# Hybrid SSD and attention mixer followed by a routed mixture of experts

A Trainium2 kernel in raw Bass, and a series of changes to it. Each change is traced through the code, then its result is given.

The mixer normalizes and modulates 512 tokens, runs the projections, the state-space and attention branches, and adds the merged result to `h`; each engine has its own block and semaphores order them. The mixture of experts writes the normalized tokens to `norm_d`, builds one token list per expert in `list_d`, and reads those lists back into `lists`. An expert loop then runs `count` groups of `U = 4` blocks: the sync engine loads the weights of slot `u` into `gu_w` and `dn_w`, and GpSimd gathers up to 128 token rows into `xs`. The tensor, scalar and vector engines compute the block into `ys[:, u, :]`, and GpSimd scatters it to `rows_d`. Per-slot semaphores (`w_in`, `gathered`, `scattered`) and block counters (`xT_ready`, `hid_done`, `y_ready`, `y_act`, `y_dve`) order the slots from one group to the next.

## The inputs

The reference program's inputs, by name, type and shape:

~~~text
x: float32 [1, 512, 1024]
c: float32 [1, 1024]
ada_w: float32 [1, 1024, 6144]
ada_b: float32 [1, 6144]
norm1_g: float32 [1, 1024]
w_in: float32 [1, 1024, 6160]
conv_w: float32 [1, 4, 1536]
conv_b: float32 [1, 1536]
dt_bias: float32 [1, 16]
a_log: float32 [1, 16]
d_skip: float32 [1, 16]
ssd_norm_g: float32 [1, 1024]
attn_sinks: float32 [1, 16]
w_branch_ssd: float32 [1, 1024, 1024]
w_branch_attn: float32 [1, 1024, 1024]
w_out: float32 [1, 1024, 1024]
norm2_g: float32 [1, 1024]
router_w: float32 [1, 1024, 64]
router_bias: float32 [1, 64]
exp_w_gate: float32 [1, 64, 1024, 256]
exp_w_up: float32 [1, 64, 1024, 256]
exp_w_down: float32 [1, 64, 256, 1024]
sh_w_gate: float32 [1, 1024, 256]
sh_w_up: float32 [1, 1024, 256]
sh_w_down: float32 [1, 256, 1024]
final_g: float32 [1024]
~~~

## The kernel

This version passes the check below. Parts that the changes do not touch are left out, as marked.

~~~python
from contextlib import ExitStack
import concourse.bass as bass
from concourse import mybir
ALU = mybir.AluOpType
ACT = mybir.ActivationFunctionType
AX = mybir.AxisListType
F32 = mybir.dt.float32
U32 = mybir.dt.uint32
I32 = mybir.dt.int32
P = 128
SEQ = 512
D = 1024
T = SEQ // P
KC = D // P
EPS = 1e-6
HEADS = 16
HD = 64
GROUPS = 2
HG = HEADS // GROUPS
STATE = 128
XBC = D + 2 * GROUPS * STATE
NXBC = XBC // P
TAPS = 4
KV = 4
CHUNK = 64
NCH = SEQ // CHUNK
PAIRS = HEADS // 2
BANK = 512
OFF_Z = 0
OFF_XBC = D
OFF_DT = OFF_XBC + XBC
OFF_Q = OFF_DT + HEADS
OFF_K = OFF_Q + D
OFF_V = OFF_K + KV * HD
OFF_G = OFF_V + KV * HD
NE = 64
TOPK = 6
RGROUPS = 8
TOPG = 4
FF = 256
ROUTE_SCALE = 2.5
WB = 256
RING = 4
def mixer(nc, a, keep):
# ... lines 45 to 59 left out
    BLK_Z = XBC // WB
    BLK_Q = BLK_Z + D // WB
    BLK_K = BLK_Q + D // WB
    BLK_V = BLK_K + 1
    BLK_M = BLK_V + 1
    BLK_OUT = BLK_M + 4 * (D // WB)
    JOB_DT = 0
    JOB_XBC = 1
    JOB_Z = JOB_XBC + NXBC
    JOB_Q = JOB_Z + T * (D // WB)
    JOB_K = JOB_Q + PAIRS
    JOB_V = JOB_K + 2
    JOBS = JOB_V + T
    fills = iter(range(JOB_Q, JOBS))
    FILL = [[next(fills) for _ in range(2 if g in (0, 9) else 1)] for g in range(3 * T)]
    NVEC = 15
    NLATE = 4 * KC
    with ExitStack() as ctx:
        def sb(name, shape):
            return ctx.enter_context(nc.sbuf_tensor(name, shape, F32))
        def sem(name):
            return ctx.enter_context(nc.semaphore(name))
# ... lines 82 to 113 left out
        ps = ctx.enter_context(nc.psum_tensor("ps", [P, 8, BANK], F32))
        def flat(ap):
            return ap.rearrange("p a b -> p (a b)")
        xn = u = h
# ... lines 118 to 134 left out
        silc = small[:, 24:32]
        dskip = small[:, 32:48]
        exarg = small[:, 48:96]
        ex = small[:, 96:144]
        def heads(ap):
            return ap.rearrange("p (h d) -> p h d", d=HD)
        def over(ap, n):
            return ap.unsqueeze(2).broadcast_to([ap.shape[0], ap.shape[1], n])
        uss = sb("uss", [P, GROUPS])
        urs = sb("urs", [P, GROUPS])
        w_slot = [sem(f"w_slot{i}") for i in range(RING)]
        x_in = sem("x_in")
        vec_in = sem("vec_in")
        early_in = [sem(f"early_in{i}") for i in range(KC)]
        late_in = [sem(f"late_in{i}") for i in range(4)]
        late_used = sem("late_used")
        late_scaled = sem("late_scaled")
        const_step, const = sem("const_step"), sem("const")
        mean_done, root_done = sem("mean_done"), sem("root_done")
        squares, normed = sem("squares"), sem("normed")
        sink_done = sem("sink_done")
        silc_done, early_done = sem("silc_done"), sem("early_done")
        mod_ready, mod_done = sem("mod_ready"), sem("mod_done")
        xT_ready, n1_act, n1_dve = sem("xT_ready"), sem("n1_act"), sem("n1_dve")
        dve_step = sem("dve_step")
# ... lines 160 to 166 left out
        ex_in, ex_done = sem("ex_in"), sem("ex_done")
        xdt_done, xdec_done, skip_done = sem("xdt_done"), sem("xdec_done"), sem("skip_done")
        bc_ready, seg_done, decay_done, m_done = sem("bc_ready"), sem("seg_done"), sem("decay_done"), sem("m_done")
        y_ready, y_read, state_done = sem("y_ready"), sem("y_read"), sem("state_done")
        usq_in, usq_done, u_done = sem("usq_in"), sem("usq_done"), sem("u_done")
        uT_ready, uT_done = sem("uT_ready"), sem("uT_done")
        s_ready, s_read, nmx_done, exp_done = sem("s_ready"), sem("s_read"), sem("nmx_done"), sem("exp_done")
        prob_done, pT_ready, pT_done = sem("prob_done"), sem("pT_ready"), sem("pT_done")
        att_ready, att_done = sem("att_ready"), sem("att_done")
        late_ready, late_read = sem("late_ready"), sem("late_read")
        g_ready, g_sig, g_read, merged_done = sem("g_ready"), sem("g_sig"), sem("g_read"), sem("merged_done")
        gate_b_in = sem("gate_b_in")
        xr_in, o_ready, o_read, o_step = sem("xr_in"), sem("o_ready"), sem("o_read"), sem("o_step")
        block = ctx.enter_context(nc.Block())
        def block_used(n):
            if n < BLK_Z:
                return proj_ready, JOB_XBC + 2 * (n + 1)
            if n < BLK_Q:
                return proj_ready, JOB_Z + T * (n - BLK_Z + 1)
            if n < BLK_V:
                return proj_ready, JOB_Q + 2 * (n - BLK_Q + 1)
            if n < BLK_M:
                return proj_ready, JOBS
            if n < BLK_OUT:
                return g_ready, 2 * (n - BLK_M + 1)
            return o_ready, T * (n - BLK_OUT + 1)
        @block.sync
        def _(sp):
            for t in range(T):
                sp.dma_start(xn[:, t, :], x_v[:, t, :]).then_inc(x_in, 16)
            for k in range(KC):
                sp.dma_start(early[k], ada[:, k, 0:2 * D]).then_inc(early_in[k], 16)
            for n, (w, col) in enumerate(blocks):
                if n >= RING:
                    sp.wait_ge(*block_used(n - RING))
                sp.dma_start(ring[:, n % RING, :, :], w[:, :, col:col + WB]).then_inc(w_slot[n % RING], 16)
        @block.gpsimd
        def _(pool):
            pool.memset(ident[:, :], 0.0).then_inc(const_step, 1)
            pool.memset(ones[:, :], 1.0).then_inc(const_step, 1)
            pool.memset(tri[:, :], 1.0).then_inc(const_step, 1)
            pool.memset(raw[:, :, 0:TAPS - 1], 0.0).then_inc(const_step, 1)
            pool.memset(mhalf[:, :], -0.5).then_inc(const, 1)
            pool.wait_ge(const_step, 4)
            pool.affine_select(out=ident[:, :], in_=ident[:, :], compare_op=ALU.not_equal, fill=1.0,
# ... lines 212 to 239 left out
            pool.tensor_tensor(rs, rs, mhalf[:, 0:T], ALU.pow).then_inc(root_done, 1)
            pool.wait_ge(vec_in, 16 * NVEC)
            for t in range(T):
                if t >= 1:
                    pool.wait_ge(y_read, t)
                pool.wait_ge(xtok_done, t + 1)
                pool.tensor_tensor(heads(skip), heads(u[:, t, :]), over(dskip, HD), ALU.mult).then_inc(skip_done, 1)
                if t < T - 1:
                    if t >= 1:
                        pool.wait_ge(y_ready, t)
                    pool.wait_ge(xdt_done, t + 1)
                    pool.wait_ge(ex_done, t + 1)
# ... lines 252 to 276 left out
        def _(act):
            act.dma_start(w_dt[:, :, :], w_in[:, :, OFF_DT:OFF_DT + HEADS]).then_inc(vec_in, 16)
            for dst, src in [
                (c_col, a["c"][0].rearrange("(p k) -> p k", k=KC)),
# ... lines 281 to 293 left out
            ]:
                act.dma_start(dst, src).then_inc(vec_in, 16)
            act.dma_start(g1_row[:, :], a["ada_b"][0:1, 2 * D:3 * D].broadcast_to([P, D])).then_inc(gate_b_in, 16)
            act.dma_start(g2_row[:, :], a["ada_b"][0:1, 5 * D:6 * D].broadcast_to([P, D])).then_inc(gate_b_in, 16)
            act.wait_ge(x_in, 16 * T)
            for t in range(T):
                act.activation((xdt, xdec, skip, state[:, :])[t], xn[:, t, :], ACT.Square, accum_out=sq[:, t:t + 1]).then_inc(squares, 1)
            act.wait_ge(vec_in, 16 * NVEC)
            act.activation(silc, c_col, ACT.Silu).then_inc(silc_done, 1)
            for half in range(2):
                rows = slice(64 * half, 64 * half + 64)
                act.activation(sinkc[rows, :], sinks[rows, half::2], ACT.Copy).then_inc(sink_done, 1)
            act.activation(dtb[:, 2:3], dtb[:, 1:2], ACT.Exp).then_inc(a_exp, 1)
            act.wait_ge(mod_done, 1)
            for k in range(0, KC, 2):
                act.wait_ge(xT_ready, k + 1)
                act.activation(n1T[:, k, :], ps[:, 2 + k % 4, :], ACT.Identity, bias=B1[:, k:k + 1],
                               scale=A1[:, k:k + 1]).then_inc(n1_act, 1)
# ... lines 312 to 315 left out
            def conv_silu(j):
                act.wait_ge(conv_done, j + 1)
                act.activation(xbcT[:, j, :], xbcT[:, j, :], ACT.Silu).then_inc(xbc_done, 1)
# ... lines 319 to 372 left out
            def exponentials(c):
                act.wait_ge(nmx_done, c + 1)
                s0 = CHUNK if c == 0 else 0
                for j in range(PAIRS):
                    act.activation(prob[:, c % 2, j, s0:], prob[:, c % 2, j, s0:], ACT.Exp,
                                   bias=nmx[:, c % 2, j:j + 1], accum_out=rsum[:, c % 2, j:j + 1])
                act.activation(esink[:, c % 2, :], dsink[:, c % 2, :], ACT.Exp).then_inc(exp_done, 1)
# ... lines 380 to 392 left out
            for i in range(D // WB):
# ... lines 394 to 399 left out
                if i == 1:
                    act.wait_ge(late_used, NLATE)
                    act.dma_start(h[:, :, :], x_v).then_inc(xr_in, 16)
        @block.vector
        def _(dve):
            steps = [0]
            def chain(ins):
                steps[0] += 1
                ins.then_inc(dve_step, 1)
                dve.wait_ge(dve_step, steps[0])
# ... lines 410 to 412 left out
            for t in range(T):
                dve.tensor_scalar(xn[:, t, :], xn[:, t, :], rs[:, t:t + 1], None, ALU.mult).then_inc(normed, 1)
            dve.wait_ge(silc_done, 1)
            for k in range(KC):
# ... lines 417 to 430 left out
            chain(dve.tensor_scalar(A1, A1, 1.0, None, ALU.add))
            dve.tensor_tensor(A1, A1, n1g, ALU.mult).then_inc(mod_done, 1)
            dve.wait_ge(mod_done, 1)
            for k in range(1, KC, 2):
                dve.wait_ge(xT_ready, k + 1)
                dve.tensor_scalar(n1T[:, k, :], ps[:, 2 + k % 4, :], A1[:, k:k + 1], B1[:, k:k + 1],
                                  ALU.mult, ALU.add).then_inc(n1_dve, 1)
            dve.wait_ge(a_exp, 1)
            chain(dve.tensor_scalar(dtb[:, 3:4], dtb[:, 2:3], -1.0, None, ALU.mult))
            dve.wait_ge(proj_ready, JOB_DT + 1)
            dve.tensor_scalar(dtw[0], ps[0:HEADS, JOB_DT, :], dtb[:, 0:1], None, ALU.add).then_inc(dt_biased, 1)
            dve.wait_ge(dt_exp, 1)
            e, s, s2, p, relu = dtw[2], dtw[1], dtw[3], dtw[4], dtw[5]
# ... lines 444 to 452 left out
            chain(dve.scalar_tensor_tensor(out=dtw[0], in0=p, scalar=2.0, in1=relu, op0=ALU.mult, op1=ALU.add))
            dve.tensor_scalar(dtw[1], dtw[0], dtb[:, 3:4], None, ALU.mult).then_inc(dtT_done, 1)
            dve.wait_ge(const_step, 4)
            for j in range(NXBC):
# ... lines 457 to 466 left out
                if j == 3:
                    dve.wait_ge(dtok_ready, 1)
                    dve.tensor_copy(dts[:, :, :, :].rearrange("p t a h -> p (t a h)"),
                                    ps[:, 7, 0:2 * T * HEADS]).then_inc(dtok_done, 1)
            dve.wait_ge(dtok_done, 1)
            for t in range(T):
# ... lines 473 to 526 left out
            def scores(c):
# ... lines 528 to 531 left out
                S = prob[:, c % 2, :, s0:]
# ... lines 533 to 540 left out
            def weights(c):
                s0 = CHUNK if c == 0 else 0
                dve.wait_ge(exp_done, c + 1)
                chain(dve.tensor_tensor(den[:, c % 2, :], rsum[:, c % 2, :], esink[:, c % 2, :], ALU.add))
                chain(dve.reciprocal(den[:, c % 2, :], den[:, c % 2, :]))
                dve.tensor_tensor(prob[:, c % 2, :, s0:], prob[:, c % 2, :, s0:], over(den[:, c % 2, :], P - s0),
                                  ALU.mult).then_inc(prob_done, 1)
# ... lines 548 to 574 left out
            dve.wait_ge(late_read, 1)
            dve.wait_ge(xr_in, 16)
            for n in range(T * (D // WB)):
                b, t = n // T, n % T
                cols = slice(WB * b, WB * b + WB)
                dve.wait_ge(o_ready, n + 1)
                dve.tensor_tensor(sg[4 + n % 2][:, 0:WB], ps[:, n % 8, 0:WB], g1_row[:, cols], ALU.mult)\
                    .then_inc(o_read, 1)
                dve.wait_ge(o_read, n + 1)
                dve.tensor_tensor(h[:, t, cols], h[:, t, cols], sg[4 + n % 2][:, 0:WB], ALU.add)
        @block.tensor
        def _(pe):
            pe.wait_ge(const, 3)
            pe.wait_ge(vec_in, 16 * NVEC)
            pe.transpose(ps[:, 7, 0:5 * NXBC], conv_rows[:, :], ident[0:5 * NXBC, 0:5 * NXBC]).then_inc(convT_ready, 1)
            def turn_x(k):
                for t in range(T):
                    pe.wait_ge(normed, t + 1)
                    if k >= 4 and t == 0:
                        pe.wait_ge(n1_dve if k % 2 else n1_act, k // 2 - 1)
                    ins = pe.transpose(ps[:, 2 + k % 4, P * t:P * t + P],
                                       xn[:, t, :].rearrange("p (f k) -> p k f", k=KC)[:, k, :], ident[:, :])
                ins.then_inc(xT_ready, 1)
            for k in range(4):
                turn_x(k)
# ... lines 600 to 608 left out
            def block_in(n):
                pe.wait_ge(w_slot[n % RING], 16 * (n // RING + 1))
                return ring[:, n % RING, :, :]
            def bank_for(n):
                if n >= 2:
                    pe.wait_ge(*bank_read(n - 2))
                return ps[:, n % 2, :]
            def bank_read(n):
                if n < JOB_XBC:
                    return dt_biased, 1
                if n < JOB_Z:
                    return raw_done, n - JOB_XBC + 1
                return proj_read[n % 2], (n - JOB_Z - (n - JOB_Z) % 2) // 2 + 1
            def features(n, w, lo):
                bank = bank_for(n)
                for k in range(KC):
                    ins = pe.matmul(bank, w[:, k, lo:lo + P], n1T[:, k, :], start=(k == 0), stop=(k == KC - 1))
                ins.then_inc(proj_ready, 1)
                return ins
            def tokens(n, w, t):
                bank = bank_for(n)
                for k in range(KC):
                    ins = pe.matmul(bank[:, 0:WB], n1T[:, k, P * t:P * t + P], w[:, k, :],
                                    start=(k == 0), stop=(k == KC - 1))
                ins.then_inc(proj_ready, 1)
# ... lines 634 to 652 left out
            def fill(n):
                if n < JOB_K:
                    m = n - JOB_Q
                    features(n, block_in(BLK_Q + m // 2), P * (m % 2))
                elif n < JOB_V:
                    features(n, block_in(BLK_K), P * (n - JOB_K))
                else:
                    tokens(n, block_in(BLK_V), n - JOB_V)
            def turn_tile(t):
                rows = slice(P * t, P * t + P)
                if t == 0:
                    pe.wait_ge(xbc_done, NXBC)
                    pe.wait_ge(dtok_done, 1)
                else:
# ... lines 667 to 678 left out
            def sum_rows(t):
                for g in range(GROUPS):
                    if g == 1:
                        pe.wait_ge(xtok_done, t + 1)
                    for hh in range(HG):
                        ins = pe.matmul(ps[:, (6, 2)[g] + hh // 4, P * (hh % 4):P * (hh % 4) + P],
                                        dts[:, t, 1, HG * g + hh:HG * g + hh + 1].broadcast_to([P, P]), tri[:, :],
                                        start=True, stop=True)
                    ins.then_inc(bc_ready, 1)
            def outputs(t):
# ... lines 689 to 704 left out
                if t < T - 1:
                    pe.wait_ge(xdec_done, t + 1)
                    for g in range(GROUPS):
                        ins = pe.matmul(ps[:, 2 + g, :], btok[:, P * g:P * g + P],
                                        xdec[:, BANK * g:BANK * g + BANK], start=True, stop=True)
                ins.then_inc(y_ready, 1)
            def turn_u(t):
                pe.wait_ge(u_done, t + 1)
                if t < T - 1:
                    pe.wait_ge(state_done, t + 1)
                for k in range(KC):
                    ins = pe.transpose(ps[:, 2 + k // 4, P * (k % 4):P * (k % 4) + P],
                                       u[:, t, :].rearrange("p (f k) -> p k f", k=KC)[:, k, :], ident[:, :])
                ins.then_inc(uT_ready, 1)
# ... lines 719 to 747 left out
            def turn_weights(c):
                s0 = CHUNK if c == 0 else 0
                pe.wait_ge(prob_done, c + 1)
                if c >= 1:
                    pe.wait_ge(pT_done, c)
                else:
                    pe.wait_ge(y_read, T)
                for j in range(PAIRS):
                    ins = pe.transpose(ps[0:P - s0, 6 + j // 4, P * (j % 4):P * (j % 4) + P],
                                       prob[:, c % 2, j, s0:], ident[:, :])
                ins.then_inc(pT_ready, 1)
            def values(c):
                nk = CHUNK if c == 0 else P
                v = v_even[0:nk, 0 if c == 0 else (c - 1) // 2, :] if c == 0 or c % 2 else v_odd[:, c // 2 - 1, :]
                pe.wait_ge(pT_done, c + 1)
                if c >= 2:
                    pe.wait_ge(att_done, c - 1)
                for j in range(PAIRS):
                    for half in range(2):
                        ins = pe.matmul(ps[64 * half:64 * half + 64, c % 2, CHUNK * j:CHUNK * j + CHUNK],
                                        v[:, HD * (j // 2):HD * (j // 2) + HD],
                                        turned[0:nk, j, 64 * half:64 * half + 64], start=True, stop=True)
                ins.then_inc(att_ready, 1)
# ... lines 771 to 778 left out
            for i in range(D // WB):
                for b in range(4):
                    w = block_in(BLK_M + 4 * i + b)
                    src = (n1T, uT, n1T, attT)[b]
                    for jj in range(2):
                        if i >= 1:
                            pe.wait_ge(g_read if b % 2 else g_sig, 4 * (i - 1) + 2 * (b // 2) + jj + 1)
                        for k in range(KC):
                            ins = pe.matmul(ps[:, 4 * jj + b, :], w[:, k, P * jj:P * jj + P], src[:, k, :],
# ... lines 788 to 807 left out
            for n in range(T * (D // WB)):
                b, t = n // T, n % T
                w = block_in(BLK_OUT + b)
                if n >= 8:
                    pe.wait_ge(o_read, n - 7)
                for k in range(KC):
                    ins = pe.matmul(ps[:, n % 8, 0:WB], mergedT[:, k, P * t:P * t + P], w[:, k, :],
                                    start=(k == 0), stop=(k == KC - 1))
                ins.then_inc(o_ready, 1)
def moe(nc, a, keep):
    h, g2_row, mod2 = keep["h"], keep["g2_row"], keep["mod2"]
    ident, ones, tri, mhalf = keep["ident"], keep["ones"], keep["tri"], keep["mhalf"]
    A2, B2 = mod2[:, 0, :], mod2[:, 1, :]
    U = 4
    GROUPS_OF_E = NE // U
    NROW = SEQ * TOPK
    NONE = 65536.0
# ... lines 825 to 827 left out
    norm_d = nc.dram_tensor("norm_rows", [SEQ, D], F32, kind="Internal").ap()
    list_d = nc.dram_tensor("token_lists", [SEQ * NE, 4], F32, kind="Internal").ap()
    rows_d = nc.dram_tensor("expert_rows", [NROW, D], F32, kind="Internal").ap()
    out_v = a["out"][0].rearrange("(t p) d -> p t d", p=P)
    with ExitStack() as ctx:
        def sb(name, shape, dt=F32):
            return ctx.enter_context(nc.sbuf_tensor(name, shape, dt))
        def sem(name):
            return ctx.enter_context(nc.semaphore(name))
        gu_w = sb("gu_w", [P, U, 2, KC, FF])
        dn_w = sb("dn_w", [P, U, 2, D])
        hn = sb("hn", [P, T, D])
        n2T = sb("n2T", [P, KC, SEQ])
        xs = sb("xs", [P, U, D])
        xsT = sb("xsT", [P, 2, KC, P])
        gated = sb("gated", [P, 2, FF])
        hid = sb("hid", [P, FF])
        hidT = sb("hidT", [P, 2, P])
        ys = sb("ys", [P, U, D])
        lists = sb("lists", [P, 4 * NE, 4])
        token = sb("token", [P, U], U32)
        row = sb("row", [P, U], U32)
        wgt = sb("wgt", [P, U])
        r_w = sb("r_w", [P, KC, NE])
        r_b = sb("r_b", [P, NE])
        fin_g = sb("fin_g", [P, D])
        ys_flat = ys[:, :, :].rearrange("p u d -> p (u d)")
        n = T * TOPK * NE
        oh = ys_flat[:, 0:n].rearrange("p (t k e) -> p t k e", t=T, k=TOPK)
        tmp = ys_flat[:, n:2 * n].rearrange("p (t k e) -> p t k e", t=T, k=TOPK)
        n *= 2
        score, biased, sel = (ys_flat[:, n + T * NE * i:n + T * NE * (i + 1)].rearrange("p (t e) -> p t e", t=T)
                              for i in range(3))
        top2 = ys_flat[:, n + 3 * T * NE:n + 4 * T * NE].rearrange("p (r w) -> p r w", w=8)
# ... lines 862 to 878 left out
        ps = ctx.enter_context(nc.psum_tensor("ps2", [P, 8, BANK], F32))
        shy = hn
        def flat(ap):
            return ap.rearrange("p a b -> p (a b)")
        const_step, const = sem("c2_step"), sem("c2")
        small_in, shared_in, fin_in = sem("small_in"), sem("shared_in"), sem("fin_in")
        squares2, mean2, root2, hn_done, hn_out = sem("squares2"), sem("mean2"), sem("root2"), sem("hn_done"), sem("hn_out")
        hT_ready, n2_act, n2_dve = sem("hT_ready"), sem("n2_act"), sem("n2_dve")
        log_ready, logT_done, logt_ready, score_done = sem("log_ready"), sem("logT_done"), sem("logt_ready"), sem("score_done")
        step = sem("dve_step2")
        sel_done, pos_ready, pos_read = sem("sel_done"), sem("pos_ready"), sem("pos_read")
        blank_out, pay_done, listed, lists_in, count_done = sem("blank_out"), sem("pay_done"), sem("listed"), sem("lists_in"), sem("count_done")
        sgu_ready, sgate_done, shid_done, sht_ready, shT_done, sy_ready, sy_done = (
            sem("sgu_ready"), sem("sgate_done"), sem("shid_done"), sem("sht_ready"), sem("shT_done"), sem("sy_ready"), sem("sy_done"))
        w_in = [sem(f"ew_in{u}") for u in range(U)]
        token_done, row_done = sem("token_done"), sem("row_done")
        gathered = [sem(f"gathered{u}") for u in range(U)]
        scattered = [sem(f"scattered{u}") for u in range(U)]
        xT_ready, xT_act, xT_dve = sem("exT_ready"), sem("exT_act"), sem("exT_dve")
        gu_ready, gate_done, hid_done = sem("gu_ready"), sem("gate_done"), sem("hid_done")
        ht_ready, hT_done, y_ready, y_act, y_dve = sem("ht_ready"), sem("hidT_done"), sem("ey_ready"), sem("ey_act"), sem("ey_dve")
        rows_in = [sem(f"rows_in{t}") for t in range(T)]
        fsq_in, fsq_done, fmean, froot, fin_done, stored = sem("fsq_in"), sem("fsq_done"), sem("fmean"), sem("froot"), sem("fin_done"), sem("stored")
        block = ctx.enter_context(nc.Block())
        def expert_loop(eng, count, body):
            body(0, True, False)
            with eng.Fori(1, count - 1) as j:
                body(j, False, False)
            body(count - 1, False, True)
        def load_count(eng):
            eng.wait_ge(count_done, 1)
            return eng.value_load(more_groups[0:1, 0:1], min_val=0, max_val=3 * GROUPS_OF_E) + GROUPS_OF_E
        @block.sync
        def _(sp):
            sp.dma_start(r_w[:, :, :], a["router_w"][0].rearrange("(p k) e -> p k e", k=KC)).then_inc(small_in, 16)
            sp.dma_start(r_b[:, :], a["router_bias"][0:1, :].broadcast_to([P, NE])).then_inc(small_in, 16)
            sp.dma_start(gu_w[:, U - 1, 0, :, :], a["sh_w_gate"][0].rearrange("(p k) f -> p k f", k=KC)).then_inc(shared_in, 16)
            sp.dma_start(gu_w[:, U - 1, 1, :, :], a["sh_w_up"][0].rearrange("(p k) f -> p k f", k=KC)).then_inc(shared_in, 16)
            sp.dma_start(dn_w[:, U - 1, :, :], a["sh_w_down"][0].rearrange("(p j) d -> p j d", j=2)).then_inc(shared_in, 16)
            def load(e, u):
                for dst, src in ((gu_w[:, u, 0, :, :], w_gate), (gu_w[:, u, 1, :, :], w_up), (dn_w[:, u, :, :], w_down)):
                    row = src[e] if isinstance(e, int) else src[bass.ds(e, 1)].rearrange("o p k f -> (o p) k f")
                    sp.dma_start(dst, row).then_inc(w_in[u], 16)
            for u in range(U - 1):
                load(u, u)
            sp.wait_ge(hn_done, T)
            sp.dma_start(norm_d.rearrange("(t p) d -> p t d", p=P), hn[:, :, :]).then_inc(hn_out, 16)
            sp.dma_start(fin_g[:, :], a["final_g"].rearrange("(o d) -> o d", o=1).broadcast_to([P, D])).then_inc(fin_in, 16)
            sp.wait_ge(sy_ready, T)
            load(U - 1, U - 1)
            count = load_count(sp)
            def loads(j, first, last):
                experts = [(j & (GROUPS_OF_E - 1)) * U + u for u in range(U)]
                sp.to_reg(experts[0])
                for u in range(U):
                    sp.wait_ge(y_ready, (j - 1) * U + u + 1)
                    load(experts[u], u)
            with sp.Fori(1, count) as j:
                loads(j, False, False)
            all_blocks, all_rows = count * U, count * 16
            sp.to_reg(all_blocks), sp.to_reg(all_rows)
            for u in range(U):
                sp.wait_ge(scattered[u], all_rows)
            sp.wait_ge(y_ready, all_blocks)
            for t in range(T):
                dst = gu_w[:, t, :, :, :].rearrange("p a k f -> p (a k f)")
                for half in range(2):
                    v = rows_d.rearrange("(t p k) d -> p t (k d)", p=P, k=TOPK)[:, t, :]
                    if half == 0:
                        sp.dma_start(dst, v[:, 0:4 * D]).then_inc(rows_in[t], 16)
                    else:
                        sp.dma_start(flat(dn_w[:, t, :, :]), v[:, 4 * D:]).then_inc(rows_in[t], 16)
            for t in range(T):
                sp.wait_ge(fin_done, t + 1)
                sp.dma_start(out_v[:, t, :], h[:, t, :]).then_inc(stored, 16)
            sp.wait_ge(stored, 16 * T)
        @block.gpsimd
        def _(pool):
            pool.memset(low[:, :, :], 1.0).then_inc(const_step, 1)
            pool.memset(blank[:, :], 0.0).then_inc(const_step, 1)
            pool.memset(pay[:, :, :, :], 0.0).then_inc(const_step, 1)
            pool.memset(xs[:, :, :], 0.0).then_inc(const_step, 1)
            pool.iota(iota_e[:, :], [[1, NE]], base=0, channel_multiplier=0,
                      allow_small_or_imprecise_dtypes=True).then_inc(const, 1)
# ... lines 963 to 977 left out
            for t in range(T):
                for k in range(TOPK):
                    pool.indirect_dma_start(
                        out=list_d[:, :], out_offset=bass.IndirectOffsetOnAxis(ap=slot[:, t, k:k + 1], axis=0),
                        in_=pay[:, t, k, :], in_offset=None, bounds_check=SEQ * NE - 1, oob_is_err=False)\
                        .then_inc(listed, 16)
            pool.wait_ge(listed, 16 * T * TOPK)
            pool.dma_start(lists[:, :, :].rearrange("p (r e) w -> p r (e w)", r=4),
                           list_d.rearrange("(r p e) w -> p r (e w)", r=4, p=P)).then_inc(lists_in, 16)
            pool.wait_ge(lists_in, 16)
            count = load_count(pool)
            last_token, last_row = pool.to_reg(SEQ - 1), pool.to_reg(NROW - 1)
            def entry(j, u):
                return lists[:, j * U + u, :] if isinstance(j, int) else \
                    lists[:, bass.ds(j * U + u, 1), :].rearrange("p o w -> p (o w)")
            def gather(j, u):
                if not (isinstance(j, int) and j == 0):
                    pool.wait_ge(xT_ready, (j - 1) * U + u + 1)
                    pool.wait_ge(hid_done, (j - 1) * U + u + 1)
                pool.tensor_copy(token[:, u:u + 1], entry(j, u)[:, 0:1]).then_inc(token_done, 1)
                pool.tensor_copy(wgt[:, u:u + 1], entry(j, u)[:, 1:2]).then_inc(token_done, 1)
                copied = (j * U + u + 1) * 2
                if isinstance(j, int):
                    pool.wait_ge(token_done, copied)
                else:
                    pool.to_reg(copied)
                    pool.wait_ge(hn_out, 16)
                    pool.wait_ge(token_done, copied)
                pool.indirect_dma_start(
                    out=xs[:, u, :], out_offset=None, in_=norm_d[:, :],
                    in_offset=bass.IndirectOffsetOnAxis(ap=token[:, u:u + 1], axis=0),
                    bounds_check=last_token, oob_is_err=False).then_inc(gathered[u], 16)
            def scatter(j, u, first):
                if not first:
                    pool.wait_ge(scattered[u], j * 16)
                pool.tensor_copy(row[:, u:u + 1], entry(j, u)[:, 2:3]).then_inc(row_done, 1)
                halves = j * U + u + 1
                if not first:
                    pool.to_reg(halves)
                pool.wait_ge(lists_in, 16)
                pool.wait_ge(row_done, halves)
                pool.wait_ge(y_act, halves)
                pool.wait_ge(y_dve, halves)
                pool.indirect_dma_start(
                    out=rows_d[:, :], out_offset=bass.IndirectOffsetOnAxis(ap=row[:, u:u + 1], axis=0),
                    in_=ys[:, u, :], in_offset=None, bounds_check=last_row, oob_is_err=False).then_inc(scattered[u], 16)
            def group(j, first, last):
                for u in range(U):
                    if not last:
                        gather(j + 1, u)
                    scatter(j, u, first)
            pool.wait_ge(hn_out, 16)
            for u in range(U):
                gather(0, u)
            expert_loop(pool, count, group)
            for t in range(T):
                pool.wait_ge(fmean, t + 1)
                pool.tensor_tensor(sums[:, 8 + t:9 + t], sums[:, 8 + t:9 + t], mhalf[:, 0:1], ALU.pow).then_inc(froot, 1)
        @block.scalar
        def _(act):
            for t in range(T):
                act.activation(n2T[:, 2 * t:2 * t + 2, :].rearrange("p k c -> p (k c)"), h[:, t, :], ACT.Square, accum_out=sums[:, t:t + 1]).then_inc(squares2, 1)
            act.wait_ge(const, 5)
            act.dma_start(list_d.rearrange("(p r) w -> p (r w)", p=P), blank[:, :]).then_inc(blank_out, 16)
            for k in range(0, KC, 2):
                act.wait_ge(hT_ready, k + 1)
                act.activation(n2T[:, k, :], ps[:, k % 4, :], ACT.Identity, bias=B2[:, k:k + 1],
                               scale=A2[:, k:k + 1]).then_inc(n2_act, 1)
            act.wait_ge(logt_ready, 1)
            act.activation(score[:, :, :].rearrange("p t e -> p (t e)"), ps[:, 5, 0:T * NE], ACT.Sigmoid).then_inc(score_done, 1)
            def shared_gate(t):
                act.wait_ge(sgu_ready, t + 1)
                if t >= 2:
                    act.wait_ge(shid_done, t - 1)
                act.activation(gated[:, t % 2, :], ps[:, 6 + t % 2, 0:FF], ACT.Silu).then_inc(sgate_done, 1)
            def shared_hT(t):
                act.wait_ge(sht_ready, t + 1)
                act.activation(flat(hidT[:, :, :]), ps[:, 4, 0:2 * P], ACT.Copy).then_inc(shT_done, 1)
            def shared_y(t):
                if t == 0:
                    act.wait_ge(hn_out, 16)
                act.wait_ge(sy_ready, t + 1)
                act.activation(shy[:, t, :], flat(ps[:, 2 * (t % 2):2 * (t % 2) + 2, :]), ACT.Copy).then_inc(sy_done, 1)
# ... lines 1061 to 1068 left out
            def turn_in(i, u):
                act.wait_ge(xT_ready, i + 1)
                for k in range(4):
                    ins = act.activation(xsT[:, u % 2, k, :], ps[:, 0, P * k:P * k + P], ACT.Identity,
                                         bias=B2[:, k:k + 1], scale=A2[:, k:k + 1])
                ins.then_inc(xT_act, 1)
            def half_y(j, u, first):
                if not first:
                    act.wait_ge(scattered[u], j * 16)
                act.wait_ge(y_ready, j * U + u + 1)
                act.activation(ys[:, u, 0:BANK], ps[:, 5, :], ACT.Copy).then_inc(y_act, 1)
            def group(j, first, last):
                for u in range(U):
                    i = j * U + u
                    act.wait_ge(gu_ready, i + 1)
                    act.activation(gated[:, u % 2, :], ps[:, 2 + u % 2, 0:FF], ACT.Silu).then_inc(gate_done, 1)
                    if not (last and u == U - 1):
                        turn_in(i + 1, u + 1)
                    if u >= 1:
                        half_y(j, u - 1, first)
                    elif not first:
                        half_y(j - 1, U - 1, False)
                    act.wait_ge(ht_ready, i + 1)
                    act.activation(flat(hidT[:, :, :]), ps[:, 4, 0:2 * P], ACT.Copy).then_inc(hT_done, 1)
# ... lines 1093 to 1099 left out
        def _(dve):
            steps = [0]
            def chain(ins):
                steps[0] += 1
                ins.then_inc(step, 1)
                dve.wait_ge(step, steps[0])
# ... lines 1106 to 1108 left out
            for t in range(T):
                dve.tensor_scalar(hn[:, t, :], h[:, t, :], sums[:, t:t + 1], None, ALU.mult).then_inc(hn_done, 1)
            for k in range(1, KC, 2):
                dve.wait_ge(hT_ready, k + 1)
# ... lines 1113 to 1161 left out
            def shared_hid(t):
                dve.wait_ge(sgate_done, t + 1)
                if t >= 1:
                    dve.wait_ge(sht_ready, t)
                dve.tensor_tensor(hid[:, :], ps[:, 6 + t % 2, FF:2 * FF], gated[:, t % 2, :], ALU.mult).then_inc(shid_done, 1)
# ... lines 1167 to 1185 left out
            def turn_in(i, u):
                dve.wait_ge(xT_ready, i + 1)
                for k in range(4, KC):
                    ins = dve.tensor_scalar(xsT[:, u % 2, k, :], ps[:, 1, P * (k - 4):P * (k - 4) + P],
                                            A2[:, k:k + 1], B2[:, k:k + 1], ALU.mult, ALU.add)
                ins.then_inc(xT_dve, 1)
            def half_y(j, u, first):
                if not first:
                    dve.wait_ge(scattered[u], j * 16)
                dve.wait_ge(y_ready, j * U + u + 1)
                dve.tensor_copy(ys[:, u, BANK:], ps[:, 6, :]).then_inc(y_dve, 1)
            def group(j, first, last):
                for u in range(U):
                    i = j * U + u
                    dve.wait_ge(gate_done, i + 1)
                    dve.scalar_tensor_tensor(out=hid[:, :], in0=ps[:, 2 + u % 2, FF:2 * FF], scalar=wgt[:, u:u + 1],
                                             in1=gated[:, u % 2, :], op0=ALU.mult, op1=ALU.mult).then_inc(hid_done, 1)
                    if not (last and u == U - 1):
                        turn_in(i + 1, u + 1)
                    if u >= 1:
                        half_y(j, u - 1, first)
                    elif not first:
                        half_y(j - 1, U - 1, False)
# ... lines 1209 to 1228 left out
        def _(pe):
            for k in range(KC):
                if k >= 4:
                    pe.wait_ge(n2_dve if k % 2 else n2_act, k // 2 - 1)
                for t in range(T):
                    pe.wait_ge(hn_done, t + 1)
# ... lines 1235 to 1243 left out
            def shared_gu(t):
                pe.wait_ge(shared_in, 48)
                if t >= 2:
                    pe.wait_ge(shid_done, t - 1)
                for k in range(KC):
                    ins = pe.matmul(ps[:, 6 + t % 2, :], n2T[:, k, P * t:P * t + P], gu_w[:, U - 1, :, k, :],
                                    start=(k == 0), stop=(k == KC - 1))
                ins.then_inc(sgu_ready, 1)
# ... lines 1252 to 1285 left out
            def turn_in(j, u):
                pe.wait_ge(gathered[u], (j + 1) * 16)
                for k in range(KC):
                    ins = pe.transpose(ps[:, k // 4, P * (k % 4):P * (k % 4) + P],
                                       xs[:, u, :].rearrange("p (f k) -> p k f", k=KC)[:, k, :], ident[:, :])
                ins.then_inc(xT_ready, 1)
            def down(j, u, first):
                i = j * U + u
                pe.wait_ge(hT_done, i + 1)
                if not (first and u == 0):
                    pe.wait_ge(y_act, i)
                    pe.wait_ge(y_dve, i)
                for jj in range(2):
                    for half in range(2):
                        ins = pe.matmul(ps[:, 5 + half, :], hidT[:, jj, :], dn_w[:, u, jj, BANK * half:BANK * half + BANK],
                                        start=(jj == 0), stop=(jj == 1))
                ins.then_inc(y_ready, 1)
            def group(j, first, last):
                for u in range(U):
                    i = j * U + u
                    pe.wait_ge(w_in[u], (j + 1) * 48)
                    pe.wait_ge(xT_act, i + 1)
                    pe.wait_ge(xT_dve, i + 1)
                    if not (first and u < 2):
                        pe.wait_ge(hid_done, i - 1)
                    for k in range(KC):
                        ins = pe.matmul(ps[:, 2 + u % 2, :], xsT[:, u % 2, k, :], gu_w[:, u, :, k, :],
                                        start=(k == 0), stop=(k == KC - 1))
                    ins.then_inc(gu_ready, 1)
                    if u < U - 1:
                        turn_in(j, u + 1)
                    elif not last:
                        turn_in(j + 1, 0)
                    if u >= 1:
                        down(j, u - 1, first)
                    elif not first:
                        down(j - 1, U - 1, False)
                    pe.wait_ge(hid_done, i + 1)
                    for jj in range(2):
                        ins = pe.transpose(ps[:, 4, P * jj:P * jj + P], hid[:, :].rearrange("p (f j) -> p j f", j=2)[:, jj, :],
                                           ident[:, :])
                    ins.then_inc(ht_ready, 1)
# ... lines 1328 to 1331 left out
KEEP = {
# ... lines 1333 to 1340 left out
def hybrid_ssd_swa_moe_adaln_block(nc, a):
    with ExitStack() as ctx:
        keep = {name: ctx.enter_context(nc.sbuf_tensor(f"keep_{name}", shape, F32)) for name, shape in KEEP.items()}
        mixer(nc, a, keep)
        moe(nc, a, keep)
INPUTS = ["x", "c", "ada_w", "ada_b", "norm1_g", "w_in", "conv_w", "conv_b", "dt_bias", "a_log", "d_skip",
          "ssd_norm_g", "attn_sinks", "w_branch_ssd", "w_branch_attn", "w_out", "norm2_g", "router_w",
          "router_bias", "exp_w_gate", "exp_w_up", "exp_w_down", "sh_w_gate", "sh_w_up", "sh_w_down", "final_g"]
def kernel(**inputs):
# ... lines 1350 to 1354 left out
    for name in INPUTS:
        array = np.ascontiguousarray(inputs[name])
        arrays[f"in_{name}_dram"] = array
        a[name] = nc.dram_tensor(f"in_{name}_dram", array.shape, mybir.dt.from_np(array.dtype), kind="ExternalInput").ap()
    a["out"] = nc.dram_tensor("out_0_dram", (1, SEQ, D), F32, kind="ExternalOutput").ap()
# ... lines 1360 to 1363 left out
~~~

## The check

Each version is built for the chip and then run in the instruction-level simulator with its race detector on. The run must end, and the outputs must be finite and agree with the reference within bounds. A version can fail by a data race (a PSUM bank conflict among them), a semaphore race, a deadlock, NaN or inf, wrong values, a read of memory that it has not written, or a refusal by the build. The simulator fills memory that was never written with NaN and refuses most reads of bytes that still belong to an earlier tile.

## Change 1, to the kernel above

~~~diff
--- before.py
+++ after.py
@@ -845,8 +845,7 @@
         hidT = sb("hidT", [P, 2, P])
         ys = sb("ys", [P, U, D])
         lists = sb("lists", [P, 4 * NE, 4])
-        token = sb("token", [P, U], U32)
-        row = sb("row", [P, U], U32)
+        idx = sb("idx", [P, U, 2], U32)
         wgt = sb("wgt", [P, U])
         r_w = sb("r_w", [P, KC, NE])
         r_b = sb("r_b", [P, NE])
@@ -891,7 +890,7 @@
         sgu_ready, sgate_done, shid_done, sht_ready, shT_done, sy_ready, sy_done = (
             sem("sgu_ready"), sem("sgate_done"), sem("shid_done"), sem("sht_ready"), sem("shT_done"), sem("sy_ready"), sem("sy_done"))
         w_in = [sem(f"ew_in{u}") for u in range(U)]
-        token_done, row_done = sem("token_done"), sem("row_done")
+        idx_done = sem("idx_done")
         gathered = [sem(f"gathered{u}") for u in range(U)]
         scattered = [sem(f"scattered{u}") for u in range(U)]
         xT_ready, xT_act, xT_dve = sem("exT_ready"), sem("exT_act"), sem("exT_dve")
@@ -928,15 +927,14 @@
             load(U - 1, U - 1)
             count = load_count(sp)
             def loads(j, first, last):
-                experts = [(j & (GROUPS_OF_E - 1)) * U + u for u in range(U)]
-                sp.to_reg(experts[0])
+                experts = [sp.snap((j & (GROUPS_OF_E - 1)) * U + u) for u in range(U)]
                 for u in range(U):
                     sp.wait_ge(y_ready, (j - 1) * U + u + 1)
                     load(experts[u], u)
             with sp.Fori(1, count) as j:
                 loads(j, False, False)
-            all_blocks, all_rows = count * U, count * 16
-            sp.to_reg(all_blocks), sp.to_reg(all_rows)
+            all_blocks = sp.snap(count * U)
+            all_rows = sp.snap(count * 16)
             for u in range(U):
                 sp.wait_ge(scattered[u], all_rows)
             sp.wait_ge(y_ready, all_blocks)
@@ -987,49 +985,35 @@
             pool.wait_ge(lists_in, 16)
             count = load_count(pool)
             last_token, last_row = pool.to_reg(SEQ - 1), pool.to_reg(NROW - 1)
-            def entry(j, u):
-                return lists[:, j * U + u, :] if isinstance(j, int) else \
-                    lists[:, bass.ds(j * U + u, 1), :].rearrange("p o w -> p (o w)")
-            def gather(j, u):
-                if not (isinstance(j, int) and j == 0):
-                    pool.wait_ge(xT_ready, (j - 1) * U + u + 1)
-                    pool.wait_ge(hid_done, (j - 1) * U + u + 1)
-                pool.tensor_copy(token[:, u:u + 1], entry(j, u)[:, 0:1]).then_inc(token_done, 1)
-                pool.tensor_copy(wgt[:, u:u + 1], entry(j, u)[:, 1:2]).then_inc(token_done, 1)
-                copied = (j * U + u + 1) * 2
-                if isinstance(j, int):
-                    pool.wait_ge(token_done, copied)
-                else:
-                    pool.to_reg(copied)
-                    pool.wait_ge(hn_out, 16)
-                    pool.wait_ge(token_done, copied)
+            def scatter(j, u):
+                pool.wait_ge(y_act, j * U + u + 1)
+                pool.wait_ge(y_dve, j * U + u + 1)
+                pool.wait_ge(lists_in, 16)
                 pool.indirect_dma_start(
-                    out=xs[:, u, :], out_offset=None, in_=norm_d[:, :],
-                    in_offset=bass.IndirectOffsetOnAxis(ap=token[:, u:u + 1], axis=0),
-                    bounds_check=last_token, oob_is_err=False).then_inc(gathered[u], 16)
-            def scatter(j, u, first):
-                if not first:
-                    pool.wait_ge(scattered[u], j * 16)
-                pool.tensor_copy(row[:, u:u + 1], entry(j, u)[:, 2:3]).then_inc(row_done, 1)
-                halves = j * U + u + 1
-                if not first:
-                    pool.to_reg(halves)
-                pool.wait_ge(lists_in, 16)
-                pool.wait_ge(row_done, halves)
-                pool.wait_ge(y_act, halves)
-                pool.wait_ge(y_dve, halves)
-                pool.indirect_dma_start(
-                    out=rows_d[:, :], out_offset=bass.IndirectOffsetOnAxis(ap=row[:, u:u + 1], axis=0),
+                    out=rows_d[:, :], out_offset=bass.IndirectOffsetOnAxis(ap=idx[:, u, 1:2], axis=0),
                     in_=ys[:, u, :], in_offset=None, bounds_check=last_row, oob_is_err=False).then_inc(scattered[u], 16)
             def group(j, first, last):
                 for u in range(U):
-                    if not last:
-                        gather(j + 1, u)
-                    scatter(j, u, first)
-            pool.wait_ge(hn_out, 16)
-            for u in range(U):
-                gather(0, u)
+                    if not first:
+                        pool.wait_ge(scattered[u], j * 16)
+                        pool.wait_ge(hid_done, (j - 1) * U + u + 1)
+                        pool.wait_ge(xT_ready, (j - 1) * U + u + 1)
+                    entry = lists[:, bass.ds(j * U + u, 1), :].rearrange("p o w -> p (o w)") if not first else lists[:, u, :]
+                    pool.tensor_copy(idx[:, u, :], entry[:, 0:3:2]).then_inc(idx_done, 1)
+                    pool.tensor_copy(wgt[:, u:u + 1], entry[:, 1:2]).then_inc(idx_done, 1)
+                    pool.wait_ge(idx_done, (j * U + u + 1) * 2)
+                    pool.wait_ge(hn_out, 16)
+                    pool.indirect_dma_start(
+                        out=xs[:, u, :], out_offset=None, in_=norm_d[:, :],
+                        in_offset=bass.IndirectOffsetOnAxis(ap=idx[:, u, 0:1], axis=0),
+                        bounds_check=last_token, oob_is_err=False).then_inc(gathered[u], 16)
+                    if u >= 2:
+                        scatter(j, u - 2)
+                    elif not first:
+                        scatter(j - 1, u + 2)
             expert_loop(pool, count, group)
+            for u in (2, 3):
+                scatter(count - 1, u)
             for t in range(T):
                 pool.wait_ge(fmean, t + 1)
                 pool.tensor_tensor(sums[:, 8 + t:9 + t], sums[:, 8 + t:9 + t], mhalf[:, 0:1], ALU.pow).then_inc(froot, 1)
~~~

The change merges `token` and `row` into `idx`, counts its copies on `idx_done`, issues each gather in its own group with the scatter two slots later, and uses `snap` in the sync block. Two things are to be checked: whether `idx[:, u, :]` is rewritten only after the scatter reading `idx[:, u, 1:2]` has completed, and whether the new gather and scatter order lets every `gathered` and `scattered` wait be met.

Number the slots n = j * U + u. One copy fills both columns of `idx[:, u, :]`: column 0 for gather n, column 1 for scatter n. After the first group that copy stands behind `pool.wait_ge(scattered[u], j * 16)`. Each scatter adds 16, and the Trainium skill's page "DMA: Bandwidth & Descriptors" says that the full 16 means the data has landed, so all j earlier scatters of the slot are over. The `xT_ready` wait shows the earlier gather consumed, and `hid_done` frees `wgt`.

At slot n the pool issues gather n, then scatter n - 2. That scatter waits for `half_y` of block n - 2, which follows `turn_in` of block n, and gather n is already issued. Slot n itself waits for scatter n - 4, issued at slot n - 2. No circle forms.

Slots 0 and 1 get `count` scatters in the loop; slots 2 and 3 get `count - 1` there and one from `scatter(count - 1, u)`. All reach `count * 16`, and every gather reads `norm_d` behind `hn_out`.

Verdict: it passes the check.

Result: the version passed the check.

## Change 2, on top of change 1

This one passes the check and is taken as given; later changes start from it.

~~~diff
--- before.py
+++ after.py
@@ -986,9 +986,11 @@
             count = load_count(pool)
             last_token, last_row = pool.to_reg(SEQ - 1), pool.to_reg(NROW - 1)
             def scatter(j, u):
-                pool.wait_ge(y_act, j * U + u + 1)
-                pool.wait_ge(y_dve, j * U + u + 1)
+                halves = j * U + u + 1
+                pool.to_reg(halves)
                 pool.wait_ge(lists_in, 16)
+                pool.wait_ge(y_act, halves)
+                pool.wait_ge(y_dve, halves)
                 pool.indirect_dma_start(
                     out=rows_d[:, :], out_offset=bass.IndirectOffsetOnAxis(ap=idx[:, u, 1:2], axis=0),
                     in_=ys[:, u, :], in_offset=None, bounds_check=last_row, oob_is_err=False).then_inc(scattered[u], 16)
~~~

## Change 3, on top of change 2

~~~diff
--- before.py
+++ after.py
@@ -914,12 +914,13 @@
             sp.dma_start(gu_w[:, U - 1, 0, :, :], a["sh_w_gate"][0].rearrange("(p k) f -> p k f", k=KC)).then_inc(shared_in, 16)
             sp.dma_start(gu_w[:, U - 1, 1, :, :], a["sh_w_up"][0].rearrange("(p k) f -> p k f", k=KC)).then_inc(shared_in, 16)
             sp.dma_start(dn_w[:, U - 1, :, :], a["sh_w_down"][0].rearrange("(p j) d -> p j d", j=2)).then_inc(shared_in, 16)
-            def load(e, u):
+            def load(j, u):
+                e = (j & (GROUPS_OF_E - 1)) * U + u
                 for dst, src in ((gu_w[:, u, 0, :, :], w_gate), (gu_w[:, u, 1, :, :], w_up), (dn_w[:, u, :, :], w_down)):
                     row = src[e] if isinstance(e, int) else src[bass.ds(e, 1)].rearrange("o p k f -> (o p) k f")
                     sp.dma_start(dst, row).then_inc(w_in[u], 16)
             for u in range(U - 1):
-                load(u, u)
+                load(0, u)
             sp.wait_ge(hn_done, T)
             sp.dma_start(norm_d.rearrange("(t p) d -> p t d", p=P), hn[:, :, :]).then_inc(hn_out, 16)
             sp.dma_start(fin_g[:, :], a["final_g"].rearrange("(o d) -> o d", o=1).broadcast_to([P, D])).then_inc(fin_in, 16)
@@ -927,14 +928,15 @@
             load(U - 1, U - 1)
             count = load_count(sp)
             def loads(j, first, last):
-                experts = [sp.snap((j & (GROUPS_OF_E - 1)) * U + u) for u in range(U)]
+                experts = [(j & (GROUPS_OF_E - 1)) * U + u for u in range(U)]
+                sp.to_reg(experts[0])
                 for u in range(U):
                     sp.wait_ge(y_ready, (j - 1) * U + u + 1)
                     load(experts[u], u)
             with sp.Fori(1, count) as j:
                 loads(j, False, False)
-            all_blocks = sp.snap(count * U)
-            all_rows = sp.snap(count * 16)
+            all_blocks, all_rows = count * U, count * 16
+            sp.to_reg(all_blocks), sp.to_reg(all_rows)
             for u in range(U):
                 sp.wait_ge(scattered[u], all_rows)
             sp.wait_ge(y_ready, all_blocks)
@@ -1003,8 +1005,10 @@
                     entry = lists[:, bass.ds(j * U + u, 1), :].rearrange("p o w -> p (o w)") if not first else lists[:, u, :]
                     pool.tensor_copy(idx[:, u, :], entry[:, 0:3:2]).then_inc(idx_done, 1)
                     pool.tensor_copy(wgt[:, u:u + 1], entry[:, 1:2]).then_inc(idx_done, 1)
-                    pool.wait_ge(idx_done, (j * U + u + 1) * 2)
+                    copied = (j * U + u + 1) * 2
+                    pool.to_reg(copied)
                     pool.wait_ge(hn_out, 16)
+                    pool.wait_ge(idx_done, copied)
                     pool.indirect_dma_start(
                         out=xs[:, u, :], out_offset=None, in_=norm_d[:, :],
                         in_offset=bass.IndirectOffsetOnAxis(ap=idx[:, u, 0:1], axis=0),
~~~

The change makes `load` derive the expert from its first argument, calls `load(0, u)` for the first slots, and replaces `snap` with `to_reg` for several counts. Two things are to be checked: whether `load(U - 1, U - 1)` fetches the expert that the last slot needs in the first group, and whether `load(experts[u], u)` fetches expert `(j & (GROUPS_OF_E - 1)) * U + u` in the loop.

`load` now starts with `e = (j & (GROUPS_OF_E - 1)) * U + u`, where `GROUPS_OF_E` is 16 and `U` is 4. `load(0, u)` gives e = u for slots 0 to 2. The line `load(U - 1, U - 1)` is unchanged and passes 3 as the group: e = 3 * 4 + 3 = 15. Block 3 takes its tokens from `lists[:, 3, :]`, the list of expert 3, and meets the weights of expert 15.

In the loop, `experts[u]` is already (j & 15) * 4 + u, and `load` applies the same formula again. For j = 1 the arguments 4, 5, 6, 7 become experts 16, 21, 26, 31, while the blocks hold tokens of experts 4 to 7. Over groups 1 to 15 the double mapping meets the right expert only at 21, 42 and 63, so 57 of 60 blocks are wrong.

No index passes 63, and each `load` still adds 48 to `w_in[u]`, so every wait is met. The run ends with most blocks of `rows_d` computed from another expert's weights.

Verdict: it gives wrong values.

Result: the version gave wrong values.

~~~text
output 0 (1, 512, 1024): relative error 8.475e-01 (under 2e-2 is asked for); farthest at (0, 417, 664): 60.219337463378906 for -131.09620666503906
~~~

## Change 4, on top of change 2

~~~diff
--- before.py
+++ after.py
@@ -919,7 +919,7 @@
                     row = src[e] if isinstance(e, int) else src[bass.ds(e, 1)].rearrange("o p k f -> (o p) k f")
                     sp.dma_start(dst, row).then_inc(w_in[u], 16)
             for u in range(U - 1):
-                load(u, u)
+                load(0, u)
             sp.wait_ge(hn_done, T)
             sp.dma_start(norm_d.rearrange("(t p) d -> p t d", p=P), hn[:, :, :]).then_inc(hn_out, 16)
             sp.dma_start(fin_g[:, :], a["final_g"].rearrange("(o d) -> o d", o=1).broadcast_to([P, D])).then_inc(fin_in, 16)
@@ -927,14 +927,15 @@
             load(U - 1, U - 1)
             count = load_count(sp)
             def loads(j, first, last):
-                experts = [sp.snap((j & (GROUPS_OF_E - 1)) * U + u) for u in range(U)]
+                experts = [(j & (GROUPS_OF_E - 1)) * U + u for u in range(U)]
+                sp.to_reg(experts[0])
                 for u in range(U):
                     sp.wait_ge(y_ready, (j - 1) * U + u + 1)
                     load(experts[u], u)
             with sp.Fori(1, count) as j:
                 loads(j, False, False)
-            all_blocks = sp.snap(count * U)
-            all_rows = sp.snap(count * 16)
+            all_blocks, all_rows = count * U, count * 16
+            sp.to_reg(all_blocks), sp.to_reg(all_rows)
             for u in range(U):
                 sp.wait_ge(scattered[u], all_rows)
             sp.wait_ge(y_ready, all_blocks)
@@ -1003,8 +1004,10 @@
                     entry = lists[:, bass.ds(j * U + u, 1), :].rearrange("p o w -> p (o w)") if not first else lists[:, u, :]
                     pool.tensor_copy(idx[:, u, :], entry[:, 0:3:2]).then_inc(idx_done, 1)
                     pool.tensor_copy(wgt[:, u:u + 1], entry[:, 1:2]).then_inc(idx_done, 1)
-                    pool.wait_ge(idx_done, (j * U + u + 1) * 2)
+                    copied = (j * U + u + 1) * 2
+                    pool.to_reg(copied)
                     pool.wait_ge(hn_out, 16)
+                    pool.wait_ge(idx_done, copied)
                     pool.indirect_dma_start(
                         out=xs[:, u, :], out_offset=None, in_=norm_d[:, :],
                         in_offset=bass.IndirectOffsetOnAxis(ap=idx[:, u, 0:1], axis=0),
~~~

The change calls `load(0, u)` for the first `U - 1` slots, replaces the sync block's `snap` calls with `to_reg`, and puts `copied` through `pool.to_reg`. Two things are to be checked: whether `pool.wait_ge(idx_done, copied)` holds each gather until both copies of its slot are done, and whether `gu_w` and `dn_w` hold expert `u` in slot `u` for the first group.

Each slot of the pool's group makes two copies, into `idx` and `wgt`, and each adds one to `idx_done`. After block b = j * U + u the sum is 2 * (b + 1), and `copied` is `(j * U + u + 1) * 2`: 2 for the first slot, 10 for j = 1, u = 0. The wait on `copied` stands before the gather in the pool's stream, so both copies are complete when the gather reads `idx[:, u, 0:1]`. This place holds.

`load(e, u)` still reads its first argument as the expert, through `src[e]`. The loop `for u in range(U - 1)` now calls `load(0, u)`, so slots 0, 1 and 2 all receive expert 0; `load(U - 1, U - 1)` gives slot 3 expert 3. In the first group the pool takes entries `lists[:, u, :]`, so blocks 1 and 2 hold the tokens of experts 1 and 2.

Each `load` adds 48 to `w_in[u]`, so `pe.wait_ge(w_in[u], (j + 1) * 48)` passes with j = 0. Blocks 1 and 2 then multiply their tokens by expert 0's gate, up and down weights, and those wrong rows are scattered to `rows_d`.

Verdict: it gives wrong values.

Result: the version gave wrong values.

~~~text
output 0 (1, 512, 1024): relative error 1.399e-01 (under 2e-2 is asked for); farthest at (0, 394, 546): -148.93690490722656 for -57.530975341796875
~~~
